# A change to a kernel

A Trainium2 kernel in raw Bass. Each change is traced through the code before it is run; then its result is given, and at the end why.

## The inputs

From the reference program:

~~~python
D_MODEL = 1024
BATCH = 1
SEQ = 128
DEPTH = 2
DEC_BATCH = 1
DEC_SEQ = 256
PAST_LEN = 128
GRID_W = 64
ROPE_BASE = 10000.0
NORM_EPS = 1e-6
N_EVEN = (DEPTH + 1) // 2
N_ODD = DEPTH // 2
D_HALF = D_MODEL // 2
A_HEAD = 64
A_HEADS = D_HALF // A_HEAD
A_DECAY_LORA = 64
A_ICLR_LORA = 64
A_GATE_LORA = 128
GN_EPS = 64e-5
CONV_W = 3
C_HEADS = 8
C_HD = D_MODEL // C_HEADS // 2
Q_BLOCK = 128
P_HEADS = 8
P_NKEYS = 128
P_EXPERTS = P_NKEYS * P_NKEYS
P_QDIM = 256
P_TOPK = 16
P_BLOCK = 128
EVEN_SPLITS = [D_HALF, D_HALF, D_HALF, A_DECAY_LORA, A_ICLR_LORA, A_GATE_LORA, D_HALF, D_HALF, D_HALF]
EVEN_IN = 3 * D_HALF + A_DECAY_LORA + A_ICLR_LORA + A_GATE_LORA + 3 * D_HALF
ODD_IN = 3 * D_MODEL
kernel_name = "hybrid_rwkv7_shortconv_diffattn_peer_dit_step"
~~~

The reference program's inputs, by name, type and shape:

~~~text
x_prompt: float32 [1, 128, 1024]
x_sample: float32 [1, 256, 1024]
c: float32 [1, 1024]
state_rwkv: float32 [1, 1, 2, 8, 64, 64]
cache_k: float32 [1, 1, 128, 8, 2, 64]
cache_v: float32 [1, 1, 128, 8, 128]
c_ctx: float32 [1024]
w_ada: float32 [2, 1024, 6144]
b_ada: float32 [2, 6144]
norm_mix: float32 [2, 1024]
norm_ffn: float32 [2, 1024]
w_in_even: float32 [1, 1024, 3328]
rwkv_w0: float32 [1, 2, 512]
rwkv_w_up: float32 [1, 2, 64, 512]
rwkv_a0: float32 [1, 2, 512]
rwkv_a_up: float32 [1, 2, 64, 512]
rwkv_g_up: float32 [1, 128, 512]
rwkv_k_k: float32 [1, 512]
rwkv_k_a: float32 [1, 512]
rwkv_r_k: float32 [1, 8, 64]
rwkv_ln_g: float32 [1, 512]
rwkv_ln_b: float32 [1, 512]
conv_w: float32 [1, 3, 512]
w_out_even: float32 [1, 1024, 1024]
w_in_odd: float32 [1, 1024, 3072]
diff_lam: float32 [1, 4, 64]
diff_subln: float32 [1, 128]
w_out_odd: float32 [1, 1024, 1024]
peer_w_q: float32 [2, 1024, 2048]
peer_sub_keys: float32 [2, 8, 2, 128, 128]
peer_u: float32 [2, 16384, 1024]
peer_v: float32 [2, 16384, 1024]
final_norm: float32 [1024]
~~~

## The kernel

This version passes the check below. Parts that the changes do not touch are left out, as marked.

~~~python
import math
from contextlib import ExitStack
import concourse.bass as bass
from concourse import mybir
F32 = mybir.dt.float32
F32R = mybir.dt.float32r
U32 = mybir.dt.uint32
BF16 = mybir.dt.bfloat16
ALU = mybir.AluOpType
ACT = mybir.ActivationFunctionType
AX_X = mybir.AxisListType.X
P = 128
# ... lines 13 to 15 left out
T = NT * P
COND = [0, 1, 1]
NH = 8
HD = 64
NF = 4
RING = 4
WB = 4
UNROLL = 8
NJ = 128
TOPK = 16
GBLK = 16
NBLK = T // GBLK
# ... lines 28 to 57 left out
    out, at = {}, 0
# ... lines 59 to 64 left out
    at = stage_tiles(0)
    return at["ada_rest"] + 16 * (G - 1) if G else at["ada_mix"]
def tile_kinds():
    kinds = []
    for name, layer, n in STREAM:
        if name == "peer":
            kinds += ["u"] * NJ + ["v"] * NJ
        else:
            kinds += ["p" if name in ("mix_in", "query") or (name, layer) == ("mix_out", 1) else "d"] * n
    seen, out = {k: 0 for k in "dpuv"}, []
    for k in kinds:
# ... lines 76 to 86 stand in the diff
DENSE = T - GATHERED
PER_ROW = P * GATHERED // P
VSLOTS = 4
GATHER_AT = {14 + c * 7 // 4: c for c in range(PER_ROW)}
LEAD = 2
CANDS = 88
LOOK = 18
ASLOTS = 4
TILES = tile_kinds()
SPLITS_BEFORE = [sum(k != "d" for k, _ in TILES[:g]) for g in range(len(TILES) + 1)]
def bc(ap, axis, n):
    a = ap.unsqueeze(axis)
    shape = list(a.shape)
    shape[axis] = n
    return a.broadcast_to(shape)
def build(nc, A):
    with ExitStack() as ctx:
        def sb(name, shape, dt=F32):
            return ctx.enter_context(nc.sbuf_tensor(name, shape, dt))
        def sb_at(name, shape, base, at, dt=F32R):
            return nc.alloc_sbuf_tensor_at(name, shape, dt, offset=base + 4 * at)
        def sem(name):
            return ctx.enter_context(nc.semaphore(name))
        ps = ctx.enter_context(nc.psum_tensor("ps", [P, 8, 512], F32))
        x = sb("x", [P, NT, D])
        ring = sb("ring", [P, RING, D])
# ... lines 113 to 127 left out
        g_dram = nc.dram_tensor("g_dram", [NBLK, P, P, GBLK], F32).ap()
# ... lines 129 to 134 left out
        def area(at, *dims):
            n = 1
            for d_ in dims:
                n *= d_
            ap = arena[:, at:at + n]
            if len(dims) == 2:
                ap = ap.rearrange("p (a b) -> p a b", a=dims[0])
            elif len(dims) == 3:
                ap = ap.rearrange("p (a b c) -> p a b c", a=dims[0], b=dims[1])
            elif len(dims) == 4:
                ap = ap.rearrange("p (a b c d) -> p a b c d", a=dims[0], b=dims[1], c=dims[2])
            return ap
        hTf = hslab
        proj = area(0, 26, T)
        R_, K_, V_, WA, GD, BG, CG, HC = 0, 4, 8, 12, 13, 14, 18, 22
# ... lines 150 to 153 left out
        KAP, BET, GAM, RHO = range(4)
# ... lines 155 to 225 left out
        gstage = area(4096, 2, P, GBLK)
        gtile = area(0, 2, DENSE // GBLK, GJ * GBLK)
# ... lines 228 to 235 left out
        SM = 24960
        ga_parts = sb_at("ga_parts", [P, 2, 2 * DENSE], abase, 26912)
        chosen_of = area(28192, 3, P)
        to_scatter = area(28576, 2, GATHERED)
# ... lines 240 to 247 left out
        ga = xnf[:, 2048:2048 + 2 * DENSE].rearrange("p (k t) -> p k t", k=2)
        sv = area(SM, 16, TOPK)
        si = area(SM + 256, 16, TOPK).bitcast(U32)
        tv = area(SM + 512, NH, TOPK)
        ti = area(SM + 640, NH, TOPK).bitcast(U32)
        ti_hi = area(SM + 768, TOPK, NH).bitcast(U32)
        ti_lo = area(SM + 896, TOPK, NH).bitcast(U32)
        ti_8 = area(SM + 1024, TOPK, NH).bitcast(U32)
        ti_b = area(SM + 1152, TOPK, NH)
        at_uv = [area(SM + 1280 + 64 * w, 64).bitcast(BF16).rearrange("p (k h) -> p k h", h=NH) for w in range(2)]
        table = [area(SM + 1408, 4 * LOOK).bitcast(BF16).rearrange("p (u h) -> p u h", h=NH),
                 area(SM + 1480, 4 * TOPK).bitcast(BF16).rearrange("p (u h) -> p u h", h=NH)]
# ... lines 260 to 265 stand in the diff
        fin_g = area(10240, D)
        cand = xnf[:, 0:NH * CANDS].rearrange("p (h c) -> p h c", h=NH)
        landed = [sem(f"weight_landed{i}") for i in range(RING)]
        multiplied = sem("multiplied")
        hi_ready = sem("hi_ready")
        lo_ready = {k: sem(f"lo_ready_{k}") for k in "puv"}
        ga_f32 = sem("ga_f32")
        ga_high = sem("ga_high")
        params_in = sem("params_in")
        feats_in = sem("feats_in")
# ... lines 276 to 351 left out
        y_odd_high = sem("y_odd_high")
        y_odd_ready = sem("y_odd_ready")
        keys_in = sem("keys_in")
        fin_in = sem("fin_in")
        scores_ready = sem("scores_ready")
        scores_taken = sem("scores_taken")
        gexp_in = sem("gexp_in")
        gexp_ready = sem("gexp_ready")
        sel_ready = sem("sel_ready")
# ... lines 361 to 367 stand in the diff
        row_w_ready = sem("row_w_ready")
        rows_summed = sem("rows_summed")
        folds_ready = sem("folds_ready")
        tile0_done = sem("tile0_done")
        tile0_copied = sem("tile0_copied")
        selT_ready = sem("selT_ready")
        selT_taken = sem("selT_taken")
        onehot_made = sem("onehot_made")
        onehot_ready = sem("onehot_ready")
# ... lines 377 to 379 left out
        g_stored = [sem(f"g_stored{i}") for i in range(2)]
# ... lines 381 to 401 left out
        def _(sp):
# ... lines 403 to 416 left out
            def stream(g0, turns, parts):
                step = len(parts)
                def turn(i):
                    for k, (src, at, inc) in enumerate(parts):
                        g = g0 + k
                        if isinstance(i, int):
                            slot_free(g)
                            tile = src[at]
                        else:
                            slot_free(g, i, step, turns)
                            tile = src[bass.ds(i * inc + at, 1)].rearrange("a p n -> (a p) n")
# ... lines 428 to 432 left out
            def load_all(src, g0, n):
# ... lines 434 to 439 left out
                for m in range(first):
                    stream(g0 + m * RING, 1, [(src, m * RING + k, 0) for k in range(RING)])
                stream(g0 + first * RING, turns - first, [(src, first * RING + k, RING) for k in range(RING)])
                for k in range(turns * RING, n):
                    stream(g0 + k, 1, [(src, k, 0)])
# ... lines 445 to 489 left out
        def _(pe):
# ... lines 491 to 567 left out
            def row_project_hT(g0, beside):
                for nb in range(2):
                    for q in range(4):
                        hi, lo = (y.rearrange("p (c n) -> p c n", c=2) for y in split_landed(g0, nb * 4 + q))
                        for cc in range(2):
                            c = 2 * q + cc
                            for t in range(NT):
                                ts = slice(t * P, (t + 1) * P)
# ... lines 576 to 607 left out
            def row_project_odd(g0):
                for n, (nb, q) in enumerate(MIX_OUT1):
# ... lines 610 to 612 left out
                    for t in range(NT):
                        ts = slice(t * P, (t + 1) * P)
# ... lines 615 to 645 left out
            def rwkv_units():
# ... lines 647 to 658 left out
                def tokens(q):
                    d, t = UNITS[q]
                    return dirv[d], d, t, slice(t * P, (t + 1) * P)
                def half_of(hf):
                    return slice(HD * hf, HD * hf + HD)
                def products(q, l_, r_):
                    dv, d, t, ts = tokens(q)
                    b = [open_fill(), open_fill()]
                    for h4 in range(4):
                        for hf in range(2):
                            kp = half_of(hf)
                            mm = pe.matmul(ps[:, b[hf], h4 * P:(h4 + 1) * P], dv[l_][kp, h4, ts], dv[r_][kp, h4, ts],
# ... lines 671 to 673 left out
                def diagonals(q):
                    dv, d, t, ts = tokens(q)
                    b = [open_fill(), open_fill()]
                    for h4 in range(4):
                        for hf in range(2):
                            kp = half_of(hf)
                            for i in range(2):
                                ti = slice(t * P + HD * i, t * P + HD * i + HD)
                                mm = pe.matmul(ps[half_of(i), b[hf], h4 * HD:(h4 + 1) * HD], dv[KAP][kp, h4, ti], dv[BET][kp, h4, ti],
# ... lines 683 to 685 left out
                def row(q, w):
                    dv, d, t, ts = tokens(q)
                    src = (dv[BET], dv[GAM], proj[:, V_:V_ + NF])[w]
                    b = open_turn()
                    for f in range(NF):
                        mm = pe.transpose(ps[:, b, f * P:(f + 1) * P], src[:, f, ts], ident)
# ... lines 692 to 694 left out
                def levels(q):
# ... lines 696 to 700 left out
                    for lv in range(1, LEVELS - 1):
                        p_at = fills[0]
                        b = [open_fill(last_x[hf]) for hf in range(2)]
                        for h4 in range(4):
                            for i in range(2):
                                kp = half_of(i)
                                for hf in range(2):
                                    out = ps[half_of(i ^ hf), b[hf], h4 * w2:(h4 + 1) * w2].rearrange("p (g s) -> p g s", s=1 << lv)
                                    mm = pe.matmul(out, S[ATM][kp, hf, h4, kp], paired(S[XM][kp, hf, h4, :], q, lv),
# ... lines 710 to 717 left out
                        for h4 in range(4):
                            for i in range(2):
                                kp = half_of(i)
                                for hf in range(2):
                                    mm = pe.matmul(ps[half_of(i ^ hf), b[hf], h4 * w2:(h4 + 1) * w2], S[XTM][kp, hf, h4, :],
                                                   PM_cols[kp, hf, h4, :], start=True, stop=True)
# ... lines 724 to 726 left out
                        if lv == LEVELS - 2:
                            t_at = turns[0]
                            for hf in range(2):
                                b = open_turn()
                                pe.wait_ge(fill_taken, last_x[hf] + 1)
                                for h4 in range(4):
                                    for i in range(2):
                                        kp = half_of(i)
                                        mm = pe.matmul(ps[kp, b, h4 * HD:(h4 + 1) * HD], S[XM][kp, hf, h4, :], ident[kp, kp],
# ... lines 736 to 755 left out
                def right_sides(q):
# ... lines 757 to 760 left out
                    if t > 0:
                        for h4 in range(4):
                            for hf in range(2):
                                kp = half_of(hf)
                                pe.matmul(ps[:, b[hf], h4 * HD:(h4 + 1) * HD], dv[KAP][kp, h4, ts], zst[d][kp, h4, :], start=(h4 == 0), stop=False,
                                          skip_group_check=True)
                    for hf in range(2):
                        for h4 in range(4):
                            h = 2 * h4 + hf
                            for i in range(2):
                                kp = half_of(i)
                                mm = pe.matmul(ps[kp, b[hf], h4 * HD:(h4 + 1) * HD], mats[q % 2][AKM][:, hf, h4, kp],
                                               rows[q % 2][2][:, h * HD:(h + 1) * HD], start=(t == 0), stop=True, skip_group_check=True)
                        mm.then_inc(fill_ready, 1)
                def solutions(q):
# ... lines 776 to 778 left out
                    for h in range(NH):
                        hs = slice(h * HD, (h + 1) * HD)
                        pe.matmul(ps[la, b, hs], S[XO][:, h % 2, h // 2, :], rhs_s[:, hs], start=True, stop=True)
                    for h in range(NH):
                        hs = slice(h * HD, (h + 1) * HD)
                        mm = pe.matmul(ps[fa, b, hs], S[XTM][fa, h % 2, h // 2, :], rhs_s[fa, hs], start=True, stop=True)
                    mm.then_inc(fill_ready, 1)
                def outputs(q):
# ... lines 787 to 789 left out
                    for m in range(0 if t > 0 else 1, 3):
                        for h in range(NH):
                            f, kp, hs = h // 2, half_of(h % 2), slice(h * HD, (h + 1) * HD)
                            o = ps[kp, b, f * P:(f + 1) * P]
                            if m == 0:
                                pe.matmul(o, zst[d][kp, f, :], dv[RHO][kp, f, ts], start=(f == 0), stop=False, skip_group_check=True)
# ... lines 796 to 802 left out
                def next_state(q):
                    b = open_fill()
                    r = rows[q % 2]
                    for h in range(NH):
                        f, hs = h // 2, slice(h * HD, (h + 1) * HD)
# ... lines 808 to 838 left out
                def between(q, lv, s):
# ... lines 840 to 870 left out
                    if q + 1 < len(UNITS):
# ... lines 872 to 883 left out
                        if s == 2 and 2 <= lv < 5:
                            row(q + 1, lv - 2)
# ... lines 886 to 892 left out
                row(0, 0)
                diagonals(0)
                row(0, 1)
                products(0, GAM, KAP)
                row(0, 2)
# ... lines 898 to 932 left out
            def attention():
                pe.wait_ge(caches_in, 64)
                pe.wait_ge(roped, 16)
                def scores(n):
# ... lines 937 to 941 left out
                    for m in range(1 if t == 0 else 2):
                        for j in range(2):
                            kp = slice(HD * j, HD * j + HD)
                            o = ps[:, 2 * (n % 2) + j, :]
                            ql_ = qk[kp, h, t * P:(t + 1) * P]
                            if t == 0:
                                mm = pe.matmul(o[:, 0:P], ql_, qk[kp, 8 + h, 0:P], start=True, stop=True)
                            elif m == 0:
                                mm = pe.matmul(o[:, 0:256], ql_, qk[kp, 8 + h, P:T], start=True, stop=True)
                            else:
                                mm = pe.matmul(o[:, 256:T], ql_, ckT[kp, h, :], start=True, stop=True)
# ... lines 953 to 992 left out
            def peer(layer):
# ... lines 994 to 1012 left out
                def chosen_T(t):
                    pe.wait_ge(sel_ready, SPREAD * layer + t - SCATTERED + 1)
                    pe.wait_ge(scores_taken, 12 * (layer + 1))
                    for w in range(3):
                        mm = pe.transpose(ps[:, 5, w * P:(w + 1) * P], sel3[:, w, :], ident)
# ... lines 1018 to 1028 left out
                for k in range(NJ):
                    for t in range(SCATTERED, NT):
                        if k == SPREAD_AT[t] - 1:
                            chosen_T(t)
                        n = k - SPREAD_AT[t]
                        if 0 <= n < SPREAD_U:
                            for q in range(PER_U):
                                gate_group(GROUPS * (SPREAD * layer + t - SCATTERED) + PER_U * n + q)
                    u_tile(k)
                pe.wait_ge(g_taken, GROUPS * SPREAD * (layer + 1))
                pe.wait_ge(selT_taken, SPREAD * (layer + 1))
                def v_products(t, nb, n, hi, lo, first=False, last=False):
                    cs = slice(nb * 512, (nb + 1) * 512)
# ... lines 1042 to 1058 left out
                def fold(nb, w):
                    src = (v_sum, ps_copy)[w]
                    return pe.matmul(ps[:, 6 + nb, :], folds[:, 64 - 64 * w:192 - 64 * w], src[:, 512 * nb:512 * nb + 512],
# ... lines 1062 to 1113 left out
        def _(act):
            order = [0]
            def chained(ins):
                order[0] += 1
                ins.then_inc(act_order, 1)
                act.wait_ge(act_order, order[0])
# ... lines 1120 to 1135 left out
            def norm_stats_by_half(n, rows, highs_at=None, highs=()):
                seen = set()
                for k, (nb, t) in enumerate(rows):
# ... lines 1139 to 1141 left out
                    cols = slice(512 * nb, 512 * nb + 512)
# ... lines 1143 to 1182 left out
            def rwkv_prep(n):
# ... lines 1184 to 1213 left out
                if 12 <= n < 18:
                    d, k = (n - 12) // 3, (n - 12) % 3
                    dv = dirv[d]
                    dst, src, sg = [[(GAM, RHO, c), (RHO, RHO, -c), (KAP, KAP, -c)], [(GAM, RHO, -c), (RHO, RHO, c), (KAP, KAP, c)]][d][k]
# ... lines 1218 to 1220 left out
                    act.activation(dv[dst], dv[src], ACT.Exp, scale=sg).then_inc(exp_ready, 1)
# ... lines 1222 to 1232 left out
            def rwkv_units():
# ... lines 1234 to 1238 left out
                def row(q, w):
                    act.activation(rows[q % 2][w], turned(), ACT.Copy).then_inc(turn_taken, 1)
                def between(q, lv, s):
# ... lines 1242 to 1252 left out
                    if q + 1 < len(UNITS):
                        if s == 2 and 2 <= lv < 5:
                            row(q + 1, lv - 2)
# ... lines 1256 to 1258 left out
                for w in range(3):
                    row(0, w)
# ... lines 1261 to 1263 left out
                for q in range(len(UNITS)):
                    for lv in range(1, LEVELS):
                        between(q, lv, 0)
                        between(q, lv, 1)
                        if lv == LEVELS - 2:
                            for hf in range(2):
                                xT = turned()[:, 0:256].rearrange("p (h m) -> p h m", h=4)
                                la = slice(HD - HD * UNITS[q][0], P - HD * UNITS[q][0])
# ... lines 1272 to 1329 left out
            def peer(layer):
                at = stage_tiles(layer)["peer"]
                for t in range(NT):
                    for b in range(4):
                        act.wait_ge(scores_ready, 12 * layer + 4 * t + b + 1)
                        act.activation(sc[t][:, 4 * b:4 * b + 4, :], ps[:, b, :].rearrange("p (a b) -> p a b", a=4),
                                       ACT.Copy).then_inc(scores_taken, 1)
                def store_block(b, blk):
                    act.dma_start(g_dram[blk].rearrange("i j t -> i (j t)"),
                                  gstage[:, b].rearrange("p j t -> p (j t)")).then_inc(g_stored[b], 16)
                def load_tiles(m, b):
                    act.dma_start(gtile[:, b], g_dram[GATHERED // GBLK:, :, bass.ds(m * GJ, GJ), :].rearrange("b i j t -> i b (j t)"))\
                       .then_inc(g_in[b], 16)
# ... lines 1343 to 1349 stand in the diff
                    act.activation(gstage[:, b, :, 4 * q:4 * q + 4].rearrange("p j t -> p t j"),
                                   ps[:, k, :].rearrange("p (t j) -> p t j", t=4), ACT.Copy).then_inc(g_taken, 1)
                    if q == 3:
                        act.wait_ge(g_taken, GROUPS * (SPREAD * layer + t - SCATTERED) + n + 1)
                        store_block(b, 8 * t + n // 4)
                for k in range(NJ):
                    for t in range(SCATTERED, NT):
                        n = k - SPREAD_AT[t]
                        if 0 <= n < SPREAD_U:
                            for q in range(PER_U):
                                take_group(t, PER_U * n + q)
                    act.wait_ge(multiplied, at + k + 1)
                    high(at + k + WB)
                    if NJ * layer + k >= ASLOTS:
# ... lines 1364 to 1378 stand in the diff
                g0 = at + NJ
                def high_in(j, r):
                    g = g0 + j
                    act.wait_ge(landed[g % RING], 16 * (g // RING + 1) + r * (16 * 2 * GJ // RING))
                    act.wait_ge(multiplied, (g - WB + 1) + r * 2 * GJ)
                    act.activation(w_hi[:, g % WB, :], ring[:, g % RING, :], ACT.Copy).then_inc(hi_ready, 1)
                for i in range(ASLOTS):
                    act.wait_ge(act_stored[i], 16 * (NJ * (layer + 1) // ASLOTS))
                with act.Fori(0, NJ // (2 * GJ) - 1) as r:
                    for b in range(2):
# ... lines 1389 to 1400 left out
            for layer in range(2):
# ... lines 1402 to 1409 left out
                else:
                    norm_evac(2)
                    take_projection(at["mix_in"], 16, qk, 24, scaled=NH)
# ... lines 1413 to 1422 left out
        def _(dve):
            order = [0]
            def chained(ins):
                order[0] += 1
                ins.then_inc(dve_order, 1)
                dve.wait_ge(dve_order, order[0])
            def tt(out, a, b, op):
                return dve.tensor_tensor(out, a, b, op)
            def modulation(part):
                layer, groups = [(0, [0]), (0, [1, 2]), (1, [0, 1, 2])][part]
                m = mods[:, layer]
                for G in groups:
                    dve.wait_ge(ada_cols_ready, 3 * layer + G + 1)
                    n = 16 * G
                    chained(tt(m[:, n:n + 16, :].rearrange("p (b c) k -> p c b k", b=4),
                               ada_cols[:, G].rearrange("p c (b k) -> p c b k", k=2),
                               bc(ft("b_ada", 48 * layer + n, 16).rearrange("p (b c) -> p c b", b=4), 3, 2), ALU.add))
                for w in [[0], [1], [0, 1]][part]:
                    nw = ft("norm_mix" if w == 0 else "norm_ffn", 8 * layer, 8)
                    ins = dve.scalar_tensor_tensor(mod_scale[:, layer, w], m[:, 24 * w + 8:24 * w + 16, :], 1.0, bc(nw, 2, 2),
# ... lines 1443 to 1446 left out
            def normalise(n, t):
# ... lines 1448 to 1450 left out
                for hf in range(2):
                    cols = slice(512 * hf, 512 * hf + 512)
# ... lines 1453 to 1496 left out
            def residual(n, k, nb, t, bank):
                if n and k == 0:
                    dve.wait_ge(gate_taken, 4 * n)
                cols = slice(512 * nb, 512 * nb + 512)
# ... lines 1501 to 1505 left out
            def after_mix(layer):
                mo = stage_tiles(layer)["mix_out"]
                done = [mo + 4 if layer else mo + 6, mo + 8]
                for k, (nb, t) in enumerate(ROWS_MIX[layer]):
# ... lines 1510 to 1516 left out
                    else:
                        dve.wait_ge(multiplied, done[nb])
# ... lines 1519 to 1542 left out
            def taps(w, lo):
                z, y = proj[:, CG:CG + NF, :], proj[:, HC:HC + NF, :]
                for f in range(NF):
                    for a, b in ((0, P), (P, T)):
                        out = y[:, f, a + 1:b] if lo else y[:, f, a:b - 1]
                        src = z[:, f, a:b - 1] if lo else z[:, f, a + 1:b]
                        ins = dve.scalar_tensor_tensor(out, src, ft("conv", w + f), out, ALU.mult, ALU.add)
                chained(ins)
            def rwkv_prep(n):
# ... lines 1552 to 1558 left out
                def centre(d):
# ... lines 1560 to 1562 left out
                    chained(tt(q4, q4, bc(half[d], 2, P), ALU.subtract))
# ... lines 1564 to 1607 left out
            def rwkv_units():
# ... lines 1609 to 1617 left out
                def half_of(hf):
                    return slice(HD * hf, HD * hf + HD)
# ... lines 1620 to 1630 left out
                def masked(q, which, mask):
                    for hf in range(2):
                        tt(mats[q % 2][which][:, hf], four(filled()), bc(mask, 1, 4), ALU.mult).then_inc(fill_taken, 1)
                def begin_x(q):
                    for hf in range(2):
                        tt(mats[q % 2][XM][:, hf], four_blocks(filled()), bc(level(q, 0), 1, 4), ALU.mult).then_inc(fill_taken, 1)
                def begin_xT(q):
                    S = mats[q % 2]
                    dve.wait_ge(fill_taken, fills[0])
                    for hf in range(2):
                        for i in range(2):
                            kp = half_of(i)
                            ins = tt(S[XTM][half_of(i ^ hf), hf], S[ATM][kp, hf, :, kp], bc(level(q, 0, 1)[kp], 1, 4), ALU.mult)
                    chained(ins)
                def end_start(q, which):
                    x8 = mats[q % 2][which].rearrange("p z h m -> p (z h) m")
                    ins = tt(x8, bc(idents[min(q, 1)], 1, NH), x8, ALU.subtract)
# ... lines 1648 to 1663 left out
                def next_state(q):
# ... lines 1665 to 1667 left out
                    if q < 2:
                        dve.tensor_tensor(zst[d], s, bc(g[:, :, t], 2, HD), ALU.mult).then_inc(fill_taken, 1)
# ... lines 1670 to 1673 left out
                        tt(zst[d], s0[:, d], bc(g[:, :, t1], 2, HD), ALU.mult).then_inc(state_ready, 1)
                    else:
                        tn = 2 if d == 0 else 1
                        chained(tt(zst[d], zst[d], s, ALU.add))
                        chained(tt(zst[d], zst[d], bc(g[:, :, t], 2, HD), ALU.mult))
                        tt(zst[d], zst[d], bc(g[:, :, tn], 2, HD), ALU.mult).then_inc(fill_taken, 1)
# ... lines 1680 to 1692 left out
                def gn_out(t):
                    ts = slice(t * P, (t + 1) * P)
# ... lines 1695 to 1785 left out
                for q in range(len(UNITS)):
                    S, first = mats[q % 2], UNITS[q][0]
                    fa, la = half_of(first), half_of(1 - first)
                    for lv in range(1, LEVELS - 1):
                        for hf in range(2):
                            tt(in_runs(PM_cols[:, hf], lv), paired_blocks(filled(), lv), bc(paired(level(q, lv), q, lv), 1, 4),
# ... lines 1792 to 1842 left out
            def attention():
# ... lines 1844 to 1847 left out
                def lowest(n):
                    nk = P if HEADS[n][0] == 0 else T
                    dve.wait_ge(sc_ready, 2 * n + 2)
                    dve.tensor_reduce(low_s[:, n, :], ps[:, 2 * (n % 2):2 * (n % 2) + 2, 0:nk], AX_X, ALU.min).then_inc(mx_ready, 1)
                def square_sums(m):
# ... lines 1853 to 1856 left out
                    return dve.tensor_reduce(oss[:, 4 * m:4 * m + 4], osq.rearrange("p (h e) -> p h e", h=4), AX_X, ALU.add)
# ... lines 1858 to 1878 left out
                for b in range(6):
                    hf, t = b // 3, b % 3
                    o3 = orow[:, t, 512 * hf:512 * hf + 512].rearrange("p (h e) -> p h e", h=4)
                    n0 = HEADS.index((t, 4 * hf))
                    tt(o3, o3, bc(odiv[:, n0:n0 + 4], 2, P), ALU.mult).then_inc(on_ready, 1)
                for b in range(6):
                    hf, t = b // 3, b % 3
                    if b == 3:
                        low(mo + 1)
                    yT = [a[:, 4 * hf:4 * hf + 4, t * P:(t + 1) * P] for a in (hT_hi, hT_lo)]
                    dve.wait_ge(y_odd_high, b + 1)
                    dve.scalar_tensor_tensor(yT[1], ps[:, b, :].rearrange("p (c m) -> p c m", c=4), lamc[:, 3:4], yT[0].bitcast(F32),
# ... lines 1891 to 1896 stand in the diff
                    lo = slice(8 * r, 8 * r + 8)
                    for hj in range(16):
                        ins = dve.max(sv[:, hj, lo], s[:, hj, :])
                        if hj % 8 == 7:
                            lows(1)
                    chained(ins)
                    for hj in range(16):
                        ins = dve.max_index(si[:, hj, lo], sv[:, hj, lo], s[:, hj, :])
                        if hj % 8 == 7:
                            lows(1)
                    if r == 0:
                        for hj in range(16):
                            ins = dve.match_replace(s[:, hj, :], sv[:, hj, lo], s[:, hj, :], -3.0e38)
                            if hj % 8 == 7:
                                lows(1)
# ... lines 1912 to 1914 left out
                tt(cand[:, :, 0:32].rearrange("p h (a b) -> p h a b", a=2), bc(sv4[:, :, 0, 0:2], 3, TOPK),
                   bc(sv4[:, :, 1, :], 2, 2), ALU.add)
                tt(cand[:, :, 32:80].rearrange("p h (a b) -> p h a b", a=6), bc(sv4[:, :, 0, 2:8], 3, 8),
                   bc(sv4[:, :, 1, 0:8], 2, 6), ALU.add)
                chained(tt(cand[:, :, 80:88], sv4[:, :, 0, 8:16], sv4[:, :, 1, 0:1].broadcast_to([P, NH, 8]), ALU.add))
                lows(1)
                dve.tensor_copy(table[0][:, 0:4, :].rearrange("p (a b) h -> p a b h", b=2), bc(si4[:, 0, 0:2, :], 2, 2))
                dve.tensor_copy(table[0][:, 4:LOOK, :], si4[:, 0, 2:TOPK, :])
                chained(dve.tensor_copy(table[1], si4[:, 1]))
                for r in range(2):
                    lo = slice(8 * r, 8 * r + 8)
                    for h in range(NH):
                        ins = dve.max(tv[:, h, lo], cand[:, h, :])
                    chained(ins)
                    lows(1)
                    for h in range(NH):
                        ins = dve.max_index(ti[:, h, lo], tv[:, h, lo], cand[:, h, :])
                    if r == 0:
                        lows(1)
                        for h in range(NH):
                            ins = dve.match_replace(cand[:, h, :], tv[:, h, lo], cand[:, h, :], -3.0e38)
                    chained(ins)
                chained(dve.tensor_copy(gsum[:, 1, :], tv[:, :, 0]))
                tt(tv, tv, bc(gsum[:, 1, :], 2, TOPK), ALU.subtract).then_inc(gexp_in, 1)
                lows(1)
# ... lines 1940 to 1947 left out
                for w, n in ((0, LOOK), (1, TOPK)):
                    lows(1)
                    m = eq[:, 0:n, :]
                    chained(tt(m, bc(at_uv[w].rearrange("p k h -> p (k h)"), 1, n), iota_u[:, 0:n, :], ALU.is_equal))
                    chained(tt(pick[:, 0:n, :].rearrange("p u (k h) -> p u k h", h=NH), m.rearrange("p u (k h) -> p u k h", h=NH),
                               bc(table[w], 2, TOPK), ALU.mult))
                    while n > 2:
                        half = n // 2
                        chained(tt(pick[:, 0:half, :], pick[:, 0:half, :], pick[:, n - half:n, :], ALU.add))
                        n -= half
                    chained(tt(sel3[:, w, :], pick[:, 0, :], pick[:, 1, :], ALU.add))
                dve.wait_ge(gexp_ready, NT * layer + t + 1)
# ... lines 1960 to 1970 stand in the diff
                    row, col = sel3[:, 0, :], sel3[:, 1, :]
                    near, far = slice(0, GATHERED), slice(GATHERED, P)
                    at = [chosen_of[:, w, :].bitcast(U32) for w in (1, 2)]
                    tt(chosen_of[:, 0, :].rearrange("p (k h) -> p h k", h=NH), tv, bc(gsum[:, 0, :], 2, TOPK), ALU.mult)
                    chained(dve.scalar_tensor_tensor(sel3[:, 2, :], col, float(P), row, ALU.mult, ALU.add))
                    chained(dve.scalar_tensor_tensor(row, row, float(P), col, ALU.mult, ALU.add))
                    dve.tensor_scalar(row, row, float(GBLK), None, ALU.mult)
                    dve.tensor_copy(at[0][near], sel3[near, 2, :])
                    chained(dve.tensor_scalar(col, sel3[:, 2, :], float(T), None, ALU.mult))
                    dve.tensor_scalar(at[0][far], row[far], sc_tok[far, 3:4], None, ALU.add)
                    dve.tensor_scalar(at[1][near], col[near], sc_tok[near, 4:5], None, ALU.add).then_inc(scatter_ready, 1)
# ... lines 1982 to 1987 stand in the diff
                chained(dve.tensor_copy(selT[:, 0:3, :], three))
                chained(tt(gate_rest, three[:, 2, :], selT[:, 2, :], ALU.subtract))
                chained(dve.tensor_copy(selT[:, 3, :], gate_rest))
                tt(selT[:, 4, :], gate_rest, selT[:, 3, :], ALU.subtract).then_inc(selT_taken, 1)
                dve.wait_ge(selT_taken, SPREAD * layer + t - SCATTERED + 1)
            def spread(layer, t, lows):
                def two(ap):
                    return ap.rearrange("p (z t) -> p z t", z=2)
                def hot(n):
                    g = GROUPS * (SPREAD * layer + t - SCATTERED) + n
                    if g >= 3:
                        dve.wait_ge(g_ready, g - 2)
                    tt(hot_u[g % 3], bc(iota_2, 1, 2), bc(two(selT[:, 0, 4 * n:4 * n + 4]), 2, P), ALU.is_equal)
                    tt(hot_v[g % 3], bc(iota_2, 1, 2), bc(two(selT[:, 1, 4 * n:4 * n + 4]), 2, P), ALU.is_equal).then_inc(onehot_made, 1)
                if t == SCATTERED:
                    dve.tensor_copy(iota_1, iota)
                    chained(dve.tensor_copy(iota_2, bc(iota, 2, 2)))
                hot(0)
                for n in range(GROUPS):
                    if n + 1 < GROUPS:
                        hot(n + 1)
                    g = GROUPS * (SPREAD * layer + t - SCATTERED) + n
                    dve.wait_ge(onehot_made, g + 1)
                    for z in range(2):
                        m = 4 * n + 2 * z
                        ins = tt(gated_hot[g % 3][:, z], bc(hot_v[g % 3][:, z], 1, PARTS), bc(selT[:, 2:2 + PARTS, m:m + 2], 2, P), ALU.mult)
                    ins.then_inc(onehot_ready, 1)
                    if n % PER_U == PER_U - 1:
                        lows(1)
            def peer(layer):
                at = stage_tiles(layer)["peer"]
                split = [0, 0]
                def lows(n):
                    n = split[1] - split[0] if n is None else min(n, split[1] - split[0])
                    for k in range(split[0], split[0] + n):
                        low(at + k)
                    split[0] += n
                split[1] = WB
                lows(None)
                dve.memset(zeros, 0.0).then_inc(zeros_ready, 1)
                number, high_part, low_part = (sc_tok[:, w:w + 1].bitcast(U32) for w in range(3))
                chained(dve.tensor_tensor_reduce(gate_rest, ident, iota, 1.0, 0.0, ALU.mult, ALU.add, sc_tok[:, 3:4]))
                dve.tensor_copy(sc_tok[:, 4:5], sc_tok[:, 3:4])
                chained(dve.tensor_copy(number, sc_tok[:, 3:4]))
                dve.tensor_scalar(high_part, number, 4, None, ALU.logical_shift_right)
                chained(dve.tensor_scalar(low_part, number, GBLK - 1, None, ALU.bitwise_and))
                chained(dve.scalar_tensor_tensor(sc_tok[:, 3:4], high_part, float(P * P * GBLK), low_part, ALU.mult, ALU.add))
                dve.tensor_copy(iota_u, bc(iota[:, 0:LOOK], 2, P))
                for t in range(NT):
                    dve.wait_ge(scores_taken, 12 * layer + 4 * (t + 1))
                    split[1] = SPREAD_AT[t] + LEAD
                    rank(layer, t, lows)
                    if t >= SCATTERED:
                        split[1] += SPREAD_U
                        spread(layer, t, lows)
                split[1] = NJ
                lows(None)
                g0 = at + NJ
                def gated(j, r):
# ... lines 2047 to 2051 left out
                    tt(ga[:, k % 2, :].rearrange("p (b t) -> p b t", t=GBLK), atile[:, b, k, :].rearrange("p (b t) -> p b t", t=GBLK),
                       gtile[:, b, :, GBLK * k:GBLK * (k + 1)], ALU.mult).then_inc(ga_f32, 1)
# ... lines 2054 to 2062 left out
                def add_row(c):
                    n = PER_ROW * layer + c
                    if c % 8 == 0:
                        dve.wait_ge(act_gathered, 16 * (n + 8))
                        some = slice(c, c + 8)
# ... lines 2068 to 2070 left out
                    src, w = v_rows[:, c % VSLOTS, :], row_w[:, c:c + 1]
                    if c == 0:
                        ins = dve.tensor_scalar(v_sum, src, w, None, ALU.mult)
                    else:
                        dve.wait_ge(rows_summed, n)
                        ins = dve.scalar_tensor_tensor(v_sum, src, w, v_sum, ALU.mult, ALU.add)
# ... lines 2077 to 2092 left out
            dve.tensor_reduce(fold, ident.rearrange("p (g c) -> p c g", g=4)[:, 0:8, :], AX_X, ALU.add).then_inc(fold_ready, 1)
# ... lines 2094 to 2123 left out
        def _(pool):
# ... lines 2125 to 2127 left out
            for d in range(2):
                for i in range(2):
                    kp = slice(HD * i, HD * i + HD)
                    pool.dma_start(lvls[0][kp, d], A["levels"][kp, d, 0:LEVELS - 1, kp]).then_inc(levels_in, 16)
            pool.wait_ge(conv_done, 1)
            pool.dma_start(s0, A["state"]).then_inc(state_in, 16)
            pool.dma_start(gup, A["gup"]).then_inc(gup_in, 16)
            for d in range(2):
                pool.wait_ge(state_ready, d + 1)
                pool.dma_start(A["out_state"][d], sfin[:, d]).then_inc(outs_done, 16)
            g_flat = g_dram.rearrange("b i j t -> (b i j t)").unsqueeze(1)
# ... lines 2139 to 2149 stand in the diff
                    pool.dma_start(to_gather[kp], chosen_of[0:GATHERED, :, c]).then_inc(chosen_moved, 16)
                pool.wait_ge(chosen_moved, 64 * (layer + 1))
                def half_tile(h):
                    for k in range(8):
                        if h and k == 0:
                            pool.wait_ge(scattered[0], 16 * (GATHERED * layer + 8 * h))
                        c = NH * k + h
                        at, gate = to_scatter[:, 1, c:c + 1].bitcast(U32), to_scatter[:, 0, c:c + 1]
                        if h == 0:
                            ins = pool.indirect_dma_start(g_flat, bass.IndirectOffsetOnAxis(at, 0), gate, None)
# ... lines 2160 to 2184 stand in the diff
                for c in range(PER_ROW):
                    n = PER_ROW * layer + c
                    if c % 8 == 0:
                        for k in range(c, c + 8):
                            pool.indirect_dma_start(act_got[:, k:k + 1], None, act_flat,
                                                    bass.IndirectOffsetOnAxis(to_gather[:, 2, k:k + 1].bitcast(U32), 0)).then_inc(act_gathered, 16)
                    if n >= VSLOTS:
                        pool.wait_ge(rows_summed, n - VSLOTS + 1)
                    pool.indirect_dma_start(v_rows[:, c % VSLOTS, :], None, A[f"v{layer}"].rearrange("j i d -> (j i) d"),
                                            bass.IndirectOffsetOnAxis(to_gather[:, 1, c:c + 1].bitcast(U32), 0)).then_inc(v_gathered[c % VSLOTS], 16)
# ... lines 2195 to 2200 left out
            pool.dma_start(cv, A["cache_v"]).then_inc(caches_in, 16)
            pool.dma_start(ropec, A["rope"]).then_inc(caches_in, 16)
            pool.dma_start(lamv, A["diff_lam"].partition_broadcast(P)).then_inc(caches_in, 16)
            pool.wait_ge(krow_ready, 2)
            pool.dma_start(A["out_k"], krow).then_inc(outs_done, 16)
            pool.wait_ge(v_taken, 6)
            pool.dma_start(A["out_v"], vrow[:, 0, :]).then_inc(outs_done, 16)
            pool.wait_ge(outs_done, 64)
            pool.wait_ge(hT_by_dve, 16)
            pool.dma_start(skT, A["keys"][1]).then_inc(keys_in, 16)
# ... lines 2211 to 2216 stand in the diff
    import numpy as np
    import concourse.bacc as bacc
    from concourse.bass_utils import run_bass_kernel_spmd
    z = {k: np.asarray(v) for k, v in inputs.items()}
    def cols(a):
        return np.asarray(a).reshape(-1, P).T
    def stationary(w):
        n = w.shape[1] // P
        return w.reshape(DC, P, n, P).transpose(2, 1, 0, 3).reshape(n, P, D)
# ... lines 2226 to 2237 left out
    up = (a[None, :] > a[:, None]).astype(np.float32)
# ... lines 2239 to 2273 left out
    arr["cache_kT"] = z["cache_k"][0, 0].reshape(P, NH, P).transpose(2, 1, 0)
# ... lines 2275 to 2277 left out
    for layer in range(2):
# ... lines 2279 to 2297 left out
    st = st.transpose(0, 3, 1, 4, 2).reshape(1, 1, 2, NH, HD, HD)
    return (r["y_prompt"].reshape(1, P, D), r["y_sample"].reshape(1, 2 * P, D), np.ascontiguousarray(st),
            r["out_k"].reshape(1, 1, P, NH, 2, HD), r["out_v"].reshape(1, 1, P, NH, 2 * HD))
~~~

## The check

Each version is built for the chip and then run in the instruction-level simulator with its race detector on. The run must end, and the outputs must be finite and agree with the reference within bounds. A version can fail by a data race, a semaphore race, a deadlock, NaN or inf, wrong values, a read of memory that it has not written, or a refusal by the build. The simulator fills memory that was never written with NaN and refuses most reads of bytes that still belong to an earlier tile.

## Change 1, to the kernel above

~~~diff
--- before.py
+++ after.py
@@ -76,11 +76,12 @@
         out.append((k, seen[k]))
         seen[k] += 1
     return out
-SPREAD_U = 16
-GROUPS = 32
+SPREAD_U = 8
+GROUPS = 16
 PER_U = GROUPS // SPREAD_U
 PARTS = 3
-SPREAD_AT = [20, 40, 60]
+SPREAD_AT = [20, 58, 96]
+EXP_AT = [15, 36, 73]
 SCATTERED = 2
 SPREAD = 3 - SCATTERED
 GATHERED = 64
@@ -260,6 +261,9 @@
         sel3 = area(SM + 1544, 3, 128)
         whole_gate = area(10496, TOPK, NH)
         whole_at = area(10624, TOPK, NH).bitcast(U32)
+        last_scatter = area(10752, 2, 64)
+        same = area(8192, 16, P)
+        place = area(10240, P)
         zeros = area(24192, 256)
         sc_tok = area(24448, 5)
         gsum = area(SM + 1928, 2, 8)
@@ -361,7 +365,8 @@
         zeros_ready = sem("zeros_ready")
         g_zeroed = sem("g_zeroed")
         scatter_ready = sem("scatter_ready")
-        scattered = [sem(f"scattered{t}") for t in range(2)]
+        scattered = [sem(f"scattered{t}") for t in range(3)]
+        last_moved = sem("last_moved")
         chosen_moved = sem("chosen_moved")
         act_gathered = sem("act_gathered")
         v_gathered = [sem(f"v_gathered{i}") for i in range(VSLOTS)]
@@ -1343,7 +1348,7 @@
                     act.dma_start(atile[:, b], act_dram[bass.ds(m * GJ, GJ), :, GATHERED:T].rearrange("j i t -> i j t")).then_inc(g_in[b], 16)
                 def take_group(t, n):
                     b, q, k = (n // 4) % 2, n % 4, n % 4
-                    done = 4 * (SPREAD * layer + t - SCATTERED) + n // 8
+                    done = 2 * (SPREAD * layer + t - SCATTERED) + n // 8
                     if q == 0 and done:
                         act.wait_ge(g_stored[b], 16 * done)
                     act.wait_ge(g_ready, GROUPS * (SPREAD * layer + t - SCATTERED) + n + 1)
@@ -1364,15 +1369,16 @@
                         act.wait_ge(act_stored[k % ASLOTS], 16 * ((NJ * layer + k) // ASLOTS))
                     act.activation(act_out[:, k % ASLOTS, :], ps[:, 6 + k % 2, 0:T], ACT.Gelu).then_inc(gelu_done, 1)
                     for t in range(NT):
-                        if k == SPREAD_AT[t] - 5:
+                        if k == EXP_AT[t]:
                             act.wait_ge(gexp_in, NT * layer + t + 1)
                             act.activation(tv, tv, ACT.Exp).then_inc(gexp_ready, 1)
                     if k in (NJ - 8, NJ - 4):
                         b = int(k == NJ - 4)
                         act.wait_ge(scattered[0], 16 * GATHERED * (layer + 1))
                         act.wait_ge(scattered[1], 16 * P * (layer + 1))
+                        act.wait_ge(scattered[2], 16 * 64 * (layer + 1))
                         for i in range(2):
-                            act.wait_ge(g_stored[i], 16 * 4 * SPREAD * (layer + 1))
+                            act.wait_ge(g_stored[i], 16 * 2 * SPREAD * (layer + 1))
                         for i in range(ASLOTS):
                             act.wait_ge(act_stored[i], 16 * (NJ * layer // ASLOTS + GJ // ASLOTS * (b + 1)))
                         load_tiles(b, b)
@@ -1891,6 +1897,20 @@
                                              ALU.mult, ALU.subtract).then_inc(y_odd_ready, 1)
                 for n in range(2, 8):
                     low(mo + n)
+            def shared_gates(t, gates, at, lows):
+                chained(dve.scalar_tensor_tensor(place, sel3[:, 0, :], float(P), sel3[:, 1, :], ALU.mult, ALU.add))
+                for m in range(8):
+                    few = slice(16 * m, 16 * m + 16)
+                    chained(tt(same, bc(place[:, few], 2, P), bc(place, 1, 16), ALU.is_equal))
+                    lows(1)
+                    chained(tt(same, same, bc(sel3[:, 2, :], 1, 16), ALU.mult))
+                    lows(1)
+                    ins = dve.tensor_reduce(gates[:, few], same, AX_X, ALU.add)
+                    if m % 2:
+                        lows(1)
+                    chained(ins)
+                chained(dve.tensor_scalar(place, place, float(GBLK), float(8 * t * P * P * GBLK), ALU.mult, ALU.add))
+                dve.tensor_scalar(at, place, sc_tok[:, 3:4], None, ALU.add).then_inc(scatter_ready, 1)
             def rank(layer, t, lows):
                 s = sc[t]
                 for r in range(2):
@@ -1960,11 +1980,8 @@
                 chained(dve.tensor_reduce(gsum[:, 0, :], tv, AX_X, ALU.add))
                 chained(dve.reciprocal(gsum[:, 0, :], gsum[:, 0, :]))
                 if t == 1:
-                    tt(whole_gate.rearrange("p k h -> p h k"), tv, bc(gsum[:, 0, :], 2, TOPK), ALU.mult)
-                    row, col = (sel3[:, w, :].rearrange("p (k h) -> p k h", h=NH) for w in range(2))
-                    chained(dve.scalar_tensor_tensor(col, row, float(P), col, ALU.mult, ALU.add))
-                    chained(dve.tensor_scalar(col, col, float(GBLK), float(8 * P * P * GBLK), ALU.mult, ALU.add))
-                    dve.tensor_scalar(whole_at, col, sc_tok[:, 3:4], None, ALU.add).then_inc(scatter_ready, 1)
+                    tt(sel3[:, 2, :].rearrange("p (k h) -> p h k", h=NH), tv, bc(gsum[:, 0, :], 2, TOPK), ALU.mult)
+                    shared_gates(t, whole_gate.rearrange("p k h -> p (k h)"), whole_at.rearrange("p k h -> p (k h)"), lows)
                     lows(None)
                     return
                 if t == 0:
@@ -1982,6 +1999,8 @@
                     lows(None)
                     return
                 tt(sel3[:, 2, :].rearrange("p (k h) -> p h k", h=NH), tv, bc(gsum[:, 0, :], 2, TOPK), ALU.mult).then_inc(sel_ready, 1)
+                dve.wait_ge(chosen_moved, 64 * (layer + 1))
+                shared_gates(t, chosen_of[:, 0, :], chosen_of[:, 1, :].bitcast(U32), lows)
                 lows(None)
                 dve.wait_ge(selT_ready, SPREAD * layer + t - SCATTERED + 1)
                 three = ps[:, 5, 0:3 * P].rearrange("p (w t) -> p w t", w=3)
@@ -2139,11 +2158,11 @@
             act_flat = act_dram.rearrange("j i t -> (j i t)").unsqueeze(1)
             def scatter_gates(layer):
                 pool.wait_ge(zeros_ready, layer + 1)
-                for blk in range(GATHERED // GBLK, 2 * P // GBLK):
+                for blk in [b for b in range(NBLK) if 4 <= b < 16 or b >= 20]:
                     pool.dma_start(g_dram[blk].rearrange("i j t -> i (j t)").rearrange("i (r c) -> i r c", c=256), bc(zeros, 1, 8))\
                         .then_inc(g_zeroed, 16)
-                pool.wait_ge(g_zeroed, 16 * 12 * (layer + 1))
-                pool.wait_ge(scatter_ready, 2 * layer + 1)
+                pool.wait_ge(g_zeroed, 16 * 16 * (layer + 1))
+                pool.wait_ge(scatter_ready, 3 * layer + 1)
                 for i in range(2):
                     kp, c = slice(HD * i, HD * i + HD), slice(GATHERED * i, GATHERED * i + GATHERED)
                     pool.dma_start(to_scatter[kp], chosen_of[GATHERED:P, 0:2, c]).then_inc(chosen_moved, 16)
@@ -2160,25 +2179,21 @@
                         else:
                             ins = pool.indirect_dma_start(g_flat, bass.IndirectOffsetOnAxis(at, 0), gate, None, compute_op=ALU.add)
                         ins.then_inc(scattered[0], 16)
-                def whole_tile(h):
-                    if h == 0:
-                        pool.wait_ge(scatter_ready, 2 * layer + 2)
+                for h in range(NH):
+                    half_tile(h)
+                pool.wait_ge(scatter_ready, 3 * layer + 2)
+                for h in range(NH):
                     for k in range(TOPK):
-                        if h and k == 0:
-                            pool.wait_ge(scattered[1], 16 * (P * layer + TOPK * h))
-                        at, gate = whole_at[:, k, h:h + 1], whole_gate[:, k, h:h + 1]
-                        if h == 0:
-                            ins = pool.indirect_dma_start(g_flat, bass.IndirectOffsetOnAxis(at, 0), gate, None)
-                        else:
-                            ins = pool.indirect_dma_start(g_flat, bass.IndirectOffsetOnAxis(at, 0), gate, None, compute_op=ALU.add)
-                        ins.then_inc(scattered[1], 16)
-                for h in range(5):
-                    half_tile(h)
-                for h in range(3):
-                    whole_tile(h)
-                    half_tile(5 + h)
-                for h in range(3, NH):
-                    whole_tile(h)
+                        pool.indirect_dma_start(g_flat, bass.IndirectOffsetOnAxis(whole_at[:, k, h:h + 1], 0), whole_gate[:, k, h:h + 1], None)\
+                            .then_inc(scattered[1], 16)
+                pool.wait_ge(scatter_ready, 3 * layer + 3)
+                for i in range(2):
+                    kp, c = slice(HD * i, HD * i + HD), slice(64 * i, 64 * i + 64)
+                    pool.dma_start(last_scatter[kp], chosen_of[64:P, 0:2, c]).then_inc(last_moved, 16)
+                pool.wait_ge(last_moved, 32 * (layer + 1))
+                for c in range(64):
+                    at, gate = last_scatter[:, 1, c:c + 1].bitcast(U32), last_scatter[:, 0, c:c + 1]
+                    pool.indirect_dma_start(g_flat, bass.IndirectOffsetOnAxis(at, 0), gate, None).then_inc(scattered[2], 16)
             def gather_rows(layer):
                 for i in range(ASLOTS):
                     pool.wait_ge(act_stored[i], 16 * (NJ * (layer + 1) // ASLOTS))
@@ -2211,6 +2226,7 @@
             scatter_gates(1)
             pool.wait_ge(selT_taken, 2 * SPREAD)
             pool.wait_ge(scattered[1], 2 * 16 * P)
+            pool.wait_ge(scattered[2], 2 * 16 * 64)
             pool.dma_start(fin_g, A["final_norm"].partition_broadcast(P)).then_inc(fin_in, 16)
             gather_rows(1)
 def kernel(**inputs):
~~~

### Trace

1. The hunks, in order.
   - Constants: `SPREAD_U` 8, `GROUPS` 16, `SPREAD_AT` [20, 58, 96], new `EXP_AT` [15, 36, 73]. `PER_U` stays 2.
   - New arena areas: `last_scatter` 10752..10880, `same` 8192..10240, `place` 10240..10368.
   - Semaphores: `scattered` gets three entries, and `last_moved` is added.
   - ACT: `done` uses 2 per layer, Exp moves to `EXP_AT`, and there is a wait on `scattered[2]` and fewer `g_stored`.
   - DVE: `shared_gates`, called for t = 1 and t = 2. The t = 2 call waits on `chosen_moved`.
   - Pool: 16 zeroed blocks, `scatter_ready` at 3 per layer, tile 1 by plain scatters without waits, and a new scatter of half of tile 2.
   - Pool tail: a wait on `scattered[2]` before `fin_g`.

2. Coverage of `g_dram`. NBLK = 24 and tile 2 holds blocks 16..23. `store_block(b, 8 * t + n // 4)` with n = 0..15 writes 16, 17, 18, 19. The zero list is 4..15 and 20..23, which is 12 + 4 = 16 DMAs and matches `16 * 16 * (layer + 1)`. Blocks 0..3 are not loaded, since `load_tiles` starts at `GATHERED // GBLK` = 4. Every loaded block is written.

3. `g_stored`. Buffer 0 takes n = 0..3 and 8..11, buffer 1 takes 4..7 and 12..15: two stores each per layer. At n = 8, `done` = 1 and the wait is 16. In layer 1, n = 0, `done` = 2 and the wait is 32, both stores of layer 0. At n = 12 of layer 1, `done` = 3, wait 48. The final wait `16 * 2 * SPREAD * (layer + 1)` agrees.

4. Does Exp deadlock with the weight splitting? ACT stops at tile K after `high(at+k+WB)` and its Gelu. Banks `6 + k % 2` then let PE do about K+1 and K+2. Taking a low split of tile k to need ACT's `high` of tile k (the body of `low` is left out), DVE may split up to K+4 before `gexp_in`.
   - t = 0: K = 15, starts at 4, and the 14 `lows` before `gexp_in` reach tile 17, below K+4 = 19. Fits.
   - t = 1: starts at 22. Printed `lows` before `gexp_in` are 6 + 4 + 1 + 3 = 14, reaching tile 35, below 40.
   - t = 2: starts at 60, reaches 73, below 77.
   
   In the other direction, ACT needs tile K done. Before `gexp_ready` three more printed splits exist (one after `gexp_in`, two in the table loop): t = 1 has split through 38, needs 36; t = 2 through 76, needs 73. Both close.

5. Does PE block at k = 95? `chosen_T(2)` waits for `sel_ready`, incremented before `shared_gates`. DVE may split only through 97, needing about 94 tiles; PE has done 0..94. At k = 96 PE waits for one-hots. DVE in `shared_gates` has no dependency on that, then waits `selT_ready`, which PE gives at k = 95. `spread` makes 16 groups and 8 splits, 98..105, one after each pair; PE uses pairs at k = 96..103. No cycle.

6. DVE waits `chosen_moved >= 64 * (layer + 1)`. The four moves per layer give 64 and rest on zeros and on `scatter_ready >= 3 * layer + 1`, from t = 0. No cycle. It also orders the rewrite of `chosen_of` after tile 0's four reads.

7. `shared_gates` arithmetic. `place` = row * 128 + col, at most 16383. `same` is [P, 16, P] in each operand, and the reduce gives [P, 16] into `gates[:, few]`. Each slot receives the sum of all gates of its token at that place, so duplicates carry equal values. The order "(k h)" matches `sel3` and the flattened `whole_gate`. The address for t = 2 is at most 4194304 + 262128 + sc_tok, with sc_tok at most 7 * 262144 + 15: under 2^24, exact in fp32. Partition 64 has high part 4, so block 16 + 4 = 20, as zeroed.

8. Same-engine hazards. The `tt` into `sel3[:, 2, :]` at t = 1 is followed by a chained operation before the first read of it. The Trainium skill warns that DVE read-after-write needs a semaphore or one intervening op; both stand here. Each write of `same` is chained before its reader, and the reduce is chained before the next write. The address output follows a chained `place`. The `lows` between a reduce and `chained(ins)` have the form used with `dve.max`.

9. Memory overlap. `gstage` ends at 8192 and `whole_gate` starts at 10496. `fin_g` covers 10240..11264, including `place` and `last_scatter`; Pool first waits for all of `scattered[1]` and `scattered[2]`, and the third `scatter_ready` covers DVE's use of `place`. Occupants of 8192..10240 are declared in left-out lines. Should the late `gtile` and activation tiles reach there, ACT waits for `scattered[2]` first, which follows DVE's last use of `same`.

10. Second-layer reuse. `last_scatter` is rewritten after ACT's k = 120 wait on `scattered[2]`, seen by Pool through later activations and `act_stored`. DVE reuses `chosen_of` and `whole_gate` after layer 0's v phase, whose loads ACT issued after the same waits. `last_moved` gets 32 per layer. `scattered[1]` gets 128 * 16 and `scattered[2]` 64 * 16, waited for only at totals.

11. Do the plain scatters race? Within one head the 16 places differ. Across heads a token may choose one expert twice: 28 * 256 / 16384, about 0.4 pairs per token were the choices uniform. The removed `wait_ge(scattered[1], ...)` used to order such pairs; now two DMAs may write the same DRAM word with nothing between. The same holds for the 64 columns of tile 2. The Trainium skill says DMAs on one engine's queue are not ordered without a completion semaphore. The words written are equal, by step 7, so either order leaves the right value. Each single DMA handles one column of 128 tokens, so its indices are unique, as that page demands. No accumulate touches those addresses: `half_tile` keeps its waits and stays in blocks 4..7.

12. Whether the detector reports this pair depends on how it resolves runtime indices. In the passing code, scatters of one head, half-tile scatters and ACT's static `store_block` already run unordered over one `g_dram`, so it does not treat a scatter as touching the whole tensor. It either skips such targets, orders one queue, or uses the true addresses; only the last would report it. The printed lines do not settle this.

13. Weighing. Counts, values, progress and reuse all close. The riskiest access is the unordered repeated write of one word in step 11, closed for values by the equal sums from `dve.tensor_reduce(gates[:, few], same, AX_X, ALU.add)`. The forecast is a pass, with a data race as the leading alternative.

Verdict before the run: it passes the check (chance of passing: 66 in 100).

### Result

The version failed with a data race.

~~~text
RaceCondition: Single-core race (core 0)
WRITE(g_dram) without proper synchronization with prior op WRITE(g_dram) that updates scattered1 to 80, but this WRITE only waited on scattered1 >= 0. Both are SDMA packets (numbered per (queue, engine) ring, over the whole run, in the order their producers registered them): prior is packet #99 on SWDGE queue 0 (qPoolDynamic) engine 5; current is packet #111 on SWDGE queue 0 (qPoolDynamic) engine 5: same ring (engine 5), but no packet from #99 up to (not including) #111 carries DMB or WB, and a bit on the later packet itself orders nothing before it. Remedy: DMB or WB on the earlier packet (or [cut]
Prior Instruction I-25707 :  PL DMACopy out=[dt.float32@g_dram_set:[[1, 6291456], [1, 1]]] in=[dt.float32@arena_set+10528:[[33024, 128], [1, 1]], dt.uint32@arena_set+10656:[[33024, 128], [1, 1]], R[Pool_last_index_25705]] queue=qPoolDynamic mode=Copy oob_is_err=True cce_op=AluOpType.bypass single_packet=False ant_dge_precooked=False  update:S[scattered1]+=16
Current Instruction I-25743 :  PL DMACopy out=[dt.float32@g_dram_set:[[1, 6291456], [1, 1]]] in=[dt.float32@arena_set+10497:[[33024, 128], [1, 1]], dt.uint32@arena_set+10625:[[33024, 128], [1, 1]], R[Pool_last_index_25741]] queue=qPoolDynamic mode=Copy oob_is_err=True cce_op=AluOpType.bypass single_packet=False ant_dge_precooked=False  update:S[scattered1]+=16
~~~

## Trying a fix

Step 11 found it. `scattered1` reaches 80 at head 0, k = 4 (`arena_set+10528`); the current write is head 1, k = 0 (`arena_set+10497`). Each head must wait for the previous head. The `last_scatter` loop has the same slip and needs head order too.

~~~diff
--- before.py
+++ after.py
@@ -2184,4 +2184,6 @@
                 pool.wait_ge(scatter_ready, 3 * layer + 2)
                 for h in range(NH):
+                    if h:
+                        pool.wait_ge(scattered[1], 16 * (P * layer + TOPK * h))
                     for k in range(TOPK):
                         pool.indirect_dma_start(g_flat, bass.IndirectOffsetOnAxis(whole_at[:, k, h:h + 1], 0), whole_gate[:, k, h:h + 1], None)\
@@ -2192,7 +2194,11 @@
                     pool.dma_start(last_scatter[kp], chosen_of[64:P, 0:2, c]).then_inc(last_moved, 16)
                 pool.wait_ge(last_moved, 32 * (layer + 1))
-                for c in range(64):
-                    at, gate = last_scatter[:, 1, c:c + 1].bitcast(U32), last_scatter[:, 0, c:c + 1]
-                    pool.indirect_dma_start(g_flat, bass.IndirectOffsetOnAxis(at, 0), gate, None).then_inc(scattered[2], 16)
+                for h in range(NH):
+                    if h:
+                        pool.wait_ge(scattered[2], 16 * (64 * layer + 8 * h))
+                    for k in range(8):
+                        c = NH * k + h
+                        at, gate = last_scatter[:, 1, c:c + 1].bitcast(U32), last_scatter[:, 0, c:c + 1]
+                        pool.indirect_dma_start(g_flat, bass.IndirectOffsetOnAxis(at, 0), gate, None).then_inc(scattered[2], 16)
             def gather_rows(layer):
                 for i in range(ASLOTS):
~~~

Places repeat only across heads, and each wait covers every scatter of the earlier heads. Slots c and c + 64, which share one column of `last_scatter`, belong to one head, so eight columns per head stay unique. Totals remain 128 and 64 DMAs per layer, and the waits rest only on DMAs already issued, so no cycle appears. The remaining risk is a second fault in the `same` area or in the tile 2 path, whose neighbours are left out. A pass is likelier. Chance of passing: 77 in 100.

The patched version passed the check.

The run confirms the per-head waits at both places together. No run tested the `last_scatter` hunk alone, and the message does not name it. The patch removes the unordered writes that the check reported, in the simulator only and not on a chip. Two scatters that name one word write equal values in either order, so it quiets the check and changes no result. It keeps the shared gates, the plain scatters and the halved spread, but gives up scatters without waits: heads of one tile no longer overlap, even for tokens that repeat no place. The printed lines show no other place to mend.

## Why change 1 failed

The deciding rule is one of ordering. Within one ring a later write is not ordered after an earlier write, and nothing is ordered across engines. The Trainium skill's DMA page leaves one remedy to the kernel author, a wait on the completion semaphore. Equal values do not supply that order.

Before the change, `whole_tile` held `pool.wait_ge(scattered[1], 16 * (P * layer + TOPK * h))` at the start of each later head. It kept the accumulates apart, and with them every pair of heads that names one word.

On a chip (not run) harm is unlikely. Both columns compare and sum the same row in the same order, so the two words are equal and either landing order leaves the right value. Here only the checker objects.

The trace in hindsight. Step 11 found the kind of pair and the removed `wait_ge(scattered[1], ...)`, then closed it with "The words written are equal". That answers wrong values, not the check, which reports two unordered writes to the same memory as a race whatever their values.

Step 12 left three detector models open. Queue ordering had little support beside the rule cited in step 11. Skipping runtime targets was a guess. True addresses fit both the passing code's freedom within a head and its waits between heads, though those waits were also needed for `compute_op=ALU.add`. By step 11's own estimate, 28 * 256 / 16384 is 0.44 pairs per token, about 56 over 128 tokens, so under that estimate a collision was nearly certain. Step 13 should therefore have ranked the race first.

Step 11's second place, the 64 unordered columns on `scattered[2]`, is open to the same fault, and the patched version waits there between heads too. Step 11 also says that each single DMA handles one column of 128 tokens. That is false for `last_scatter`, where one DMA carries slots c and c + 64 of the same 64 tokens; its indices are unique because both slots belong to one head. The recounts of steps 2, 3 and 7 hold; the largest address is 6291455, the last word of `g_dram`.

To carry over. When a change drops the waits between DMAs that write equal values, as between the scatters here, check whether two of the DMAs can name the same word. Equal values keep the result right but do not order the writes, and this check fails on that alone.
